# A change to a kernel

A Trainium2 kernel in Tile for eight cores. Each change is traced through the code before it is run; then its result is given, and at the end why.

## The inputs

From the reference program:

~~~python
D_MODEL = 1024
BATCH = 1
SEQ = 1024
DEPTH = 1
GLA_HEADS = 4
GLA_DK = 64
GLA_DV = 128
GLA_RANK = 16
GLA_TAU = 16.0
GLA_CHUNK = 16
DIFF_HEADS = 4
DIFF_DH = 64
DIFF_DV = 2 * DIFF_DH
Q_BLOCK = 128
ALIBI_MAX_BIAS = 8.0
D_FF = 2816
EPS = 1e-6
N_BRANCH = 2
N_MOD = 9
GLA_KW = GLA_HEADS * GLA_DK
GLA_VW = GLA_HEADS * GLA_DV
DIFF_QW = DIFF_HEADS * 2 * DIFF_DH
DIFF_VW = DIFF_HEADS * DIFF_DV
IN_SIZES = (GLA_KW, GLA_KW, GLA_VW, GLA_VW, GLA_RANK, DIFF_QW, DIFF_QW, DIFF_VW, N_BRANCH * D_MODEL)
IN_COLS = GLA_KW * 2 + GLA_VW * 2 + GLA_RANK + DIFF_QW * 2 + DIFF_VW + N_BRANCH * D_MODEL
kernel_name = "hybrid_gla_diffattn_macaron_adaln"
_drawn_inputs = setup_float32
def setup_float32(seed: int = 0) -> dict:
    key = jax.random.key(0)
    ks = jax.random.split(key, 24)
    L, D = DEPTH, D_MODEL
    nrm = jax.random.normal
    def gain(k, n):
        return 1.0 + 0.02 * nrm(k, (L, n), jnp.float32)
    return {
        "x": nrm(ks[0], (BATCH, SEQ, D), jnp.float32),
        "c": nrm(ks[1], (BATCH, D), jnp.float32),
        "w_ada": nrm(ks[2], (L, D, N_MOD * D), jnp.float32) * (0.5 * D ** -0.5),
        "b_ada": 0.02 * nrm(ks[3], (L, N_MOD * D), jnp.float32),
        "ffn1_norm": gain(ks[4], D),
        "ffn1_w_in": nrm(ks[5], (L, D, 2 * D_FF), jnp.float32) * D ** -0.5,
        "ffn1_w_out": nrm(ks[6], (L, D_FF, D), jnp.float32) * D_FF ** -0.5,
        "mix_norm": gain(ks[7], D),
        "w_in": nrm(ks[8], (L, D, IN_COLS), jnp.float32) * D ** -0.5,
        "gla_alpha_w2": nrm(ks[9], (L, GLA_RANK, GLA_KW), jnp.float32) * GLA_RANK ** -0.5,
        "gla_alpha_b": 0.1 * nrm(ks[10], (L, GLA_KW), jnp.float32),
        "gla_head_norm": gain(ks[11], GLA_DV),
        "diff_lq1": 0.1 * nrm(ks[12], (L, DIFF_DH), jnp.float32),
        "diff_lk1": 0.1 * nrm(ks[13], (L, DIFF_DH), jnp.float32),
        "diff_lq2": 0.1 * nrm(ks[14], (L, DIFF_DH), jnp.float32),
        "diff_lk2": 0.1 * nrm(ks[15], (L, DIFF_DH), jnp.float32),
        "diff_head_norm": gain(ks[16], DIFF_DV),
        "w_branch_a": nrm(ks[17], (L, GLA_VW, D), jnp.float32) * GLA_VW ** -0.5,
        "w_branch_b": nrm(ks[18], (L, DIFF_VW, D), jnp.float32) * DIFF_VW ** -0.5,
        "w_out": nrm(ks[19], (L, D, D), jnp.float32) * D ** -0.5,
        "ffn2_norm": gain(ks[20], D),
        "ffn2_w_in": nrm(ks[21], (L, D, 2 * D_FF), jnp.float32) * D ** -0.5,
        "ffn2_w_out": nrm(ks[22], (L, D_FF, D), jnp.float32) * D_FF ** -0.5,
        "final_norm": 1.0 + 0.02 * nrm(ks[23], (D,), jnp.float32),
    }
def setup_float32(seed=0):
    import zlib
    import numpy as np
    out = dict(_drawn_inputs(seed))
    spreads = {}
    factors = {'b_ada': 2.951,
     'ffn1_norm': 8.0,
     'mix_norm': 8.0,
     'gla_alpha_b': 8.0,
     'gla_head_norm': 23.342,
     'diff_lq1': 7.387,
     'diff_lk1': 3.125,
     'diff_lq2': 64.0,
     'diff_lk2': 6.233,
     'diff_head_norm': 64.0,
     'ffn2_norm': 30.442,
     'final_norm': 8.42}
    for name, (base, spread) in spreads.items():
        noise = np.random.default_rng([zlib.crc32(name.encode()), seed]).standard_normal(out[name].shape)
        drawn = base * np.exp(spread * noise) if base else spread * noise
        out[name] = __import__('jax').numpy.asarray(drawn.astype(out[name].dtype))
    for name, factor in factors.items():
        out[name] = (out[name] * factor).astype(out[name].dtype)
    return out
def setup_inputs():
    return {k: jnp.asarray(v).astype(jnp.bfloat16) for k, v in setup_float32(0).items()}
~~~

## The kernel

This version passes the check below. Parts that the changes do not touch are left out, as marked.

~~~python
import numpy as np
from concourse import mybir, bass
from concourse.libnrt import (
    TRN2_NUM_CORES_PER_NODE as NODE,
    PhysicalAddress,
    get_dma_mask_from_physical,
    logical_to_physical_core_id,
)
from concourse.kernels.custom_comms.operand import DstId, remote_transfer
BF = mybir.dt.bfloat16
HF = mybir.dt.float16
F32 = mybir.dt.float32
# ... lines 13 to 15 left out
G = [list(range(8))]
SYNC = mybir.DependencyInfo(mybir.DependencyClass.Sync, mybir.DependencyReason.DATA)
# ... lines 18 to 25 left out
    t = np.zeros((8, 16), np.float32)
    for r in range(8):
        h, z = r // 2, r % 2
        t[r, 0:8] = [1.0 if m < r else 0.0 for m in range(8)]
        t[r, 8] = float(z == 0)
        t[r, 9] = float(z == 1)
        t[r, 10] = 128.0 * z
        t[r, 11] = 8.0 * 2.0 ** (-8.0 * (h + 1) / 4.0)
    return t
def kernel(tc, ins, outs):
    nc = tc.nc
# ... lines 37 to 44 stand in the diff
            def mask(a, b):
                pa = logical_to_physical_core_id(base + a, arm.node_id_4, trn_type="TRN2")
                pb = logical_to_physical_core_id(base + b, arm.node_id_4, trn_type="TRN2")
                return pb, get_dma_mask_from_physical(pa, pb)
            d = dst_of(rank)
            if d is not None:
                pd, m = mask(rank, d)
                cc.remote_dma_fused(
                    [
                        remote_transfer(
                            dst_ids=[DstId(rid=arm.pa.rid, pnc=PhysicalAddress.from_phys(pd).pnc)],
                            dma_engine_mask=m,
                            remote_sem=sem.sem,
                            src=in_of(rank),
                            dst=out_of(rank),
# ... lines 60 to 102 stand in the diff
        tc.manual_schedule(),
    ):
        def big():
            return pp.tile([128, 2, 512], F32, name="big", tag="big", bufs=2)
        def sm(shape=(128, 512), dt=F32):
            return pp.tile(list(shape), dt, name="sm", tag="sm", bufs=4)
        def ring(shape):
            return sb.tile(list(shape), BF, name="w", tag="w", bufs=22)
        def s4(shape, dt=F32):
            return sb.tile(list(shape), dt, name="s4", tag="s4", bufs=4)
        def s2(shape, dt=BF):
            return sb.tile(list(shape), dt, name="s2", tag="s2", bufs=5)
        def st(n=8):
            return sb.tile([128, n], F32, name="st", tag="st", bufs=16)
        dmy = sb.tile([128, 8], F32, name="dmy")
        wada = ins["w_ada"]
        crow = sb.tile([8, 128], BF, name="crow")
        rows1 = sb.tile([24, 128], BF, name="rows1")
        rows2 = sb.tile([76, 128], BF, name="rows2")
# ... lines 122 to 124 left out
        S.dma_start(out=crow[:], in_=vec(ins["c"]))
        S.dma_start(out=rows1[0:8, :], in_=vec(ins["ffn1_norm"]))
        S.dma_start(out=rows1[8:24, :], in_=vec(ins["b_ada"], 0, 16))
        x2 = sb.tile([128, 2, 1024], BF, name="x2", tag="X4a")
        nc.sync.dma_start(out=x2[:, 0, :], in_=ins["x"][0, bass.ds(pid * 128, 128), :])
        adaA = sb.tile([128, 8, 256], BF, name="adaA", tag="X4c")
        adaA_dma = nc.sync.dma_start(out=adaA[:], in_=wada[0, :, bass.ds(pid * 256, 256)].rearrange("(k p) f -> p k f", p=128))
        nc.sync.dma_start(out=x2[:, 1, :], in_=ins["x"][0, bass.ds(nc.s_assert_within(pid * 128 + 128 - z * 256, 0, 896), 128), :])
        S.preload_act_table_set("silu_and_others")
        flow = []
        def ld(out, in_):
            n = out.shape[1]
            h = max(1, n // 2)
            for k in range(0, n, h):
# ... lines 139 to 146 stand in the diff
            c0 = max(0, c * 256 - 128)
            if c == 0:
                first = ring((128, 2, 8, 128))
                t = [first[:, 0], first[:, 1]]
            else:
                t = [ring((128, 8, 256))[:] for _ in range(2)]
            for gu in range(2):
                ld(out=t[gu], in_=W[0, :, bass.ds(z * 1408 + (gu * 2816 + c0), wd)].rearrange("(k p) f -> p k f", p=128))
            return t
        def load_rows(W, n):
            ts = []
            for c in range((n + 1) // 2):
# ... lines 159 to 161 left out
                ts.append(t)
            return ts
        def load_cols(W, c0, n):
            ts = []
            for c in range(0, n, 256):
                t = ring((128, 8, 256))
                ld(out=t[:], in_=W[0, :, c0 + c : c0 + c + 256].rearrange("(k p) f -> p k f", p=128))
                ts.append(t)
            return ts
        F1 = ins["ffn1_w_in"]
        f1i = [ffn_in_piece(F1, c) for c in range(2)]
        nc.sync.dma_start(out=rows2[0:8, :], in_=vec(ins["mix_norm"]))
        nc.sync.dma_start(out=rows2[8:16, :], in_=vec(ins["ffn2_norm"]))
        nc.sync.dma_start(out=rows2[16:72, :], in_=vec(ins["b_ada"], 16, 56))
        nc.sync.dma_start(out=rows2[72:74, :], in_=vec(ins["gla_alpha_b"]))
        nc.sync.dma_start(out=rows2[74:75, :], in_=vec(ins["gla_head_norm"]))
        nc.sync.dma_start(out=rows2[75:76, :], in_=vec(ins["diff_head_norm"]))
# ... lines 179 to 182 left out
        w2b = sb.tile([16, 256], BF, name="w2b")
        nc.sync.dma_start(out=w2b[:], in_=ins["gla_alpha_w2"][0, :, :])
        lqk = sb.tile([128, 4, 64], BF, name="lqk")
        for i, n in enumerate(("diff_lq1", "diff_lk1", "diff_lq2", "diff_lk2")):
            nc.sync.dma_start(out=lqk[:, i, :], in_=ins[n][0, :].partition_broadcast(128))
        adaB = []
        for i in range(4):
# ... lines 190 to 192 left out
            adaB.append(t)
        f1i += [ffn_in_piece(F1, c) for c in range(4, 6)]
        f1o = load_rows(ins["ffn1_w_out"], 11)
        ones = sb.tile([128, 128], BF, name="ones")
# ... lines 197 to 201 left out
        ident = sb.tile([128, 128], BF, name="ident")
        P.affine_select(out=ident[:], in_=ones[:], pattern=[[-1, 128]], compare_op=OP.is_equal, fill=0.0, base=0, channel_multiplier=1)
        identh = sb.tile([128, 128], HF, name="identh")
# ... lines 205 to 207 left out
        P.memset(ones16[:], 1)
        P.affine_select(out=cmask[:], in_=ones16[:], pattern=[[1, 128]], compare_op=OP.is_ge, fill=0.0, base=0, channel_multiplier=-1)
        def rstd(out, ssq, n, w):
            t = sb.tile([128, w], F32, name="rst%d" % w, tag="rst%d" % w, bufs=2)
            V.tensor_scalar(out=t[:], in0=ssq, scalar1=1.0 / n, scalar2=EPS, op0=OP.mult, op1=OP.add)
            P.tensor_tensor(out=out, in0=t[:], in1=mh[:, 0:w], op=OP.pow)
# ... lines 214 to 216 left out
        pc = sm((128, 8), BF)
        T.transpose(pc[:, 0:8], crow[:], ident[0:8, 0:8])
        cact = sb.tile([128, 8], HF, name="cact")
        S.activation(out=cact[:], in_=pc[:, 0:8], func=AF.Silu)
        ssx = st(3)
        junk = s2((128, 1024))
        S.activation(out=junk[:], in_=x2[:, 0, :], func=AF.Square, accum_out=ssx[:, 0:1])
        pc1 = sm((128, 24), BF)
        T.transpose(pc1[:, 0:24], rows1[:], ident[0:24, 0:24])
        warm = sm((128, 128))
        def warmup(n):
            for _ in range(n):
                T.matmul(warm[:, 0:128], ones[:], ones[:], start=True, stop=True)
        warmup(24)
        cols1 = sb.tile([128, 24], F32, name="cols1")
        V.tensor_copy(out=cols1[:], in_=pc1[:, 0:24])
        modc = sb.tile([128, 72], F32, name="modc")
        gA = sb.tile([128, 8, 2], F32, name="gA")
        gB = sb.tile([128, 8, 7], F32, name="gB")
        def ada(wt, nt, dst):
            pm = sm((128, 8))
            for t in range(nt):
                for k in range(8):
# ... lines 240 to 248 stand in the diff
                T.matmul(pm[:, t : t + 1], adaA[:, k, t * 128 : t * 128 + 128], cact[:, k : k + 1], start=(k == 0), stop=(k == 7))
        warmup(16)
        mine = sb.tile([128, 2], F32, name="mine2")
        V.tensor_copy(out=mine[:], in_=pm[:, 0:2])
        junk = s2((128, 1024))
        V.scalar_tensor_tensor(out=junk[:, 0:512], in0=x2[:, 1, 0:512], scalar=1.0, in1=x2[:, 1, 0:512], op0=OP.mult, op1=OP.mult, accum_out=ssx[:, 1:2])
        junk = s2((128, 1024))
        S.activation(out=junk[:, 0:512], in_=x2[:, 1, 512:1024], func=AF.Square, accum_out=ssx[:, 2:3])
        V.tensor_tensor(out=ssx[:, 1:2], in0=ssx[:, 1:2], in1=ssx[:, 2:3], op=OP.add)
        rx = st(2)
        t2_ = st(2)
        V.tensor_scalar(out=t2_[:, 0:2], in0=ssx[:, 0:2], scalar1=1.0 / 1024, scalar2=EPS, op0=OP.mult, op1=OP.add)
        with tc.collective(replica_groups=G, shared_outs=[gA[:]], sems=1) as cc:
            inc = cc.remote_dma_broadcast_einops(gA[:], mine[:], remote_sem=cc.sems[0], repeat="R p f -> S p R f")
            P.tensor_tensor(out=rx[:, 0:2], in0=t2_[:, 0:2], in1=mh[:, 0:2], op=OP.pow)
            cc.wait_inc(cc.sems[0], inc, acquire=[gA[:]])
        dgx = sb.tile([128, 2, 128], HF, name="dgx")
# ... lines 266 to 269 left out
        for d in range(8):
            for o in range(2):
                T.matmul(puv[d // 4][:, d % 4, o, :], x2[:, o, d * 128 : d * 128 + 128], dgx[:, o, :], start=True, stop=True)
        A1 = sb.tile([128, 8], F32, name="A1")
        V.tensor_tensor(out=modc[:, 0:16], in0=gA[:].rearrange("p a b -> p (a b)"), in1=cols1[:, 8:24], op=OP.add)
        V.scalar_tensor_tensor(out=A1[:], in0=modc[:, 8:16], scalar=1.0, in1=cols1[:, 0:8], op0=OP.add, op1=OP.mult)
        uT = sb.tile([128, 2, 8, 128], HF, name="uT", tag="uT")
        for d in range(8):
            src = puv[d // 4][:, d % 4, :, :]
            if d % 2 == 0:
# ... lines 280 to 285 stand in the diff
        w2 = sb.tile([16, 256], F32, name="w2")
        T8 = sb.tile([128, 1024], F32, name="T8", tag="X4b")
        P.iota(out=T8[:], pattern=[[1, 1024]], base=-768, channel_multiplier=-1, allow_small_or_imprecise_dtypes=True)
        P.tensor_scalar(out=T8[:], in0=T8[:], scalar1=tab[:, 10:11], scalar2=None, op0=OP.subtract)
        tm = s4((128, 1024))
        P.tensor_scalar(out=tm[:], in0=T8[:], scalar1=0.0, scalar2=-3e30, op0=OP.is_gt, op1=OP.mult)
        P.tensor_scalar(out=T8[:], in0=T8[:], scalar1=tab[:, 11:12], scalar2=None, op0=OP.mult)
        P.tensor_tensor(out=T8[:], in0=T8[:], in1=tm[:], op=OP.add)
        nm = sb.tile([128, 8], F32, name="nm")
        zz = sb.tile([128, 8], F32, name="zz")
# ... lines 296 to 299 left out
        def misc(ft):
            if ft == 2:
                pt = sm((128, 8, 128), BF)
# ... lines 303 to 305 left out
            if ft == 4:
                pc2 = sm((128, 76), BF)
# ... lines 308 to 311 left out
            if ft == 5:
# ... lines 313 to 318 left out
            if ft == 8:
                ada(adaB, 7, gB)
        def ffn_in_ft(uT, wi, dst, ft, toks, dt, scale):
            w = wi[(ft + 1) // 2]
            off = ((ft + 1) % 2) * 128 if ft else 0
            n = toks.stop - toks.start
            ps = sm((128, 2, n * 128))
            for gu in range(2):
                for k in range(8):
                    T.matmul(ps[:, gu, 0 : n * 128].rearrange("p (o t) -> p o t", o=n), w[gu][:, k, off : off + 128], uT[:, toks, k, :], start=(k == 0), stop=(k == 7))
            sg = sb.tile([128, n * 128], dt, name="sg", tag="sg", bufs=3)
            S.activation(out=sg[:], in_=ps[:, 0, 0 : n * 128], func=AF.Silu)
            a, b = sg[:], ps[:, 1, 0 : n * 128]
            if n == 1:
                a, b = [t.rearrange("p (b t) -> p b t", b=2) for t in (a, b)]
            V.scalar_tensor_tensor(out=dst, in0=a, scalar=scale, in1=b, op0=OP.mult, op1=OP.mult)
        for ft in range(11):
            ffn_in_ft(uT, f1i, aT[:, ft, :], ft, slice(0, 2), HF, 0.125)
            misc(ft)
        V.tensor_tensor(out=modc[:, 16:72], in0=gB[:].rearrange("p a b -> p (a b)"), in1=cols2[:, 16:72], op=OP.add)
# ... lines 339 to 345 left out
        V.tensor_scalar(out=gt3[:], in0=modc[:, 64:72], scalar1=0.5, scalar2=None, op0=OP.mult)
        V.scalar_tensor_tensor(out=A2[:], in0=modc[:, 32:40], scalar=1.0, in1=cols2[:, 0:8], op0=OP.add, op1=OP.mult)
        V.scalar_tensor_tensor(out=A3[:], in0=modc[:, 56:64], scalar=1.0, in1=cols2[:, 8:16], op0=OP.add, op1=OP.mult)
        WI = ins["w_in"]
        wdq = load_cols(WI, 1552, 512)
        wdk = load_cols(WI, 2064, 512)
        wdv = load_cols(WI, 2576, 512)
        wgqk = load_cols(WI, 0, 512)
        wga = sb.tile([128, 8, 16], BF, name="wga")
        nc.sync.dma_start(out=wga[:], in_=WI[0, :, 1536:1552].rearrange("(k p) f -> p k f", p=128))
# ... lines 356 to 363 stand in the diff
            for i in range(4):
                for k in range(nk):
                    T.matmul(ps[:, i, :], wt[k // 2][:, k % 2, (4 * c + i) * 128 : (4 * c + i) * 128 + 128], rhs(k), start=(k == 0), stop=(k == nk - 1))
            return ps
        for c in range(2):
            o = out_T(c, f1o, lambda k: aT[:, k, 128:256], 11)
            for i in range(4):
                S.activation(out=sendb[c][:, i, :], in_=o[:, i, :], func=AF.Copy, scale=gt1[:, 4 * c + i : 4 * c + i + 1])
        S.preload_act_table_set("natural_log_exp_and_others")
        S.activation(out=ls[:, 0:2], in_=ls[:, 0:2], func=AF.Exp)
        nlam = sb.tile([128, 1], F32, name="nlam")
        V.tensor_scalar(out=nlam[:], in0=ls[:, 1:2], scalar1=ls[:, 0:1], scalar2=LAM0, op0=OP.subtract, op1=OP.subtract)
        isc = sb.tile([128, 1], F32, name="isc")
        S.activation(out=isc[:], in_=nlam[:], func=AF.Abs)
        V.tensor_scalar(out=isc[:], in0=isc[:], scalar1=1.0, scalar2=None, op0=OP.add)
# ... lines 379 to 385 stand in the diff
            hA = s4((128, 8, 128))
            for i in range(8):
                V.tensor_scalar(out=hA[:, i, :], in0=hT[:, i, :], scalar1=A[:, i : i + 1], scalar2=None, op0=OP.mult)
            tmp = s4((128, 8, 128))
            for i in range(8):
                V.tensor_tensor(out=tmp[:, i, :], in0=hA[:, i, :], in1=r[:], op=OP.mult)
                if i in (4, 6, 7):
                    V.tensor_scalar(out=dst(i), in0=tmp[:, i, :], scalar1=B[:, i : i + 1], scalar2=None, op0=OP.add)
                else:
                    S.activation(out=dst(i), in_=tmp[:, i, :], func=AF.Identity, bias=B[:, i : i + 1])
        for i in range(8):
            if i % 4 == 0:
                po = out_T(i // 4, f1o, lambda k: aT[:, k, 0:128], 11)
            V.scalar_tensor_tensor(out=h1T[:, i, :], in0=po[:, i % 4, :], scalar=gt1[:, i : i + 1], in1=xT[:, i, :], op0=OP.mult, op1=OP.add)
        sq = s2((128, 8, 128))
        pssq = sm((128, 128))
        for g in range(2):
            gs_ = slice(4 * g, 4 * g + 4)
            V.tensor_tensor(out=h1T[:, gs_, :], in0=h1T[:, gs_, :], in1=recvb[g][:], op=OP.add)
            S.activation(out=sq[:, gs_, :], in_=h1T[:, gs_, :], func=AF.Square)
            for i in range(4 * g, 4 * g + 4):
                T.matmul(pssq[:, 0:128], ones[:], sq[:, i, :], start=(i == 0), stop=(i == 7))
# ... lines 408 to 414 stand in the diff
                for k in range(8):
                    T.matmul(ps[:, c, :], w[c // 2][:, k, (c % 2) * 128 : (c % 2) * 128 + 128], u2[:, k, :], start=(k == 0), stop=(k == 7))
            return ps
        def proj(w):
            ps = sm((128, 512))
            for c in range(2):
                for k in range(8):
                    T.matmul(ps[:, c * 256 : c * 256 + 256], u2[:, k, :], w[c][:, k, :], start=(k == 0), stop=(k == 7))
            return ps
        sv = [t[:].rearrange("p (h z) f -> p h z f", z=2) for t in srcA]
        def twice(i, c, ps):
            src = ps[:, 0:2, :].unsqueeze(2).to_broadcast([128, 2, 2, 128])
            if c == 0:
                S.activation(out=sv[i][:, 0:2], in_=src, func=AF.Copy)
            else:
                V.tensor_copy(out=sv[i][:, 2:4], in_=src)
        for i, w in enumerate((wdq, wdk)):
            for c in range(2):
                ps = sm((128, 2, 128))
                for a in range(2):
                    for k in range(8):
                        T.matmul(ps[:, a, :], w[c][:, k, a * 128 : a * 128 + 128], u2[:, k, :], start=(k == 0), stop=(k == 7))
                twice(i, c, ps)
        for c in range(2):
            ps = sm((128, 2, 128))
# ... lines 440 to 449 stand in the diff
            nb = 2 * j + 2
            sps = [big(), big()]
            for c in range(0, nb, 4):
                for i in range(2):
                    n = min(4, nb - c)
                    T.matmul(
                        sps[i][:, c // 4, 0 : n * 128].rearrange("p (b f) -> p b f", f=128),
                        qs[i * 64 : i * 64 + 64, j, :],
                        rcvA[1][i * 64 : i * 64 + 64, c : c + n, :],
                        start=True,
# ... lines 460 to 462 left out
        def soft_dve(j):
# ... lines 464 to 466 left out
            for i in range(2):
# ... lines 468 to 473 left out
                a["sp"].append(sp)
        def soft_act(j):
            a = att[j]
            n = a["nb"] * 128
            for i in range(2):
                p_ = s2((128, 1024))
                S.activation(out=p_[:, 0:n], in_=a["sp"][i][:, 0:n], func=AF.Exp, bias=a["m"][:, i : i + 1], accum_out=a["l"][:, i : i + 1])
                a["p"].append(p_)
        def diag(j):
# ... lines 483 to 486 left out
            dg = sb.tile([128, 2, 128], HF, name="dga", tag="dga", bufs=2)
# ... lines 488 to 490 left out
        def pat(j):
            a = att[j]
            nb = a["nb"]
            at = s2((128, 8, 128))
            for c in range(0, nb, 4):
                n = min(4, nb - c)
                ps = sm((128, 4, 128))
                for b in range(n):
                    for i in range(2):
                        T.matmul(ps[:, b, :], a["p"][i][:, (c + b) * 128 : (c + b) * 128 + 128], a["dg"][:, i, :], start=(i == 0), stop=(i == 1))
                S.activation(out=at[:, c : c + n, :], in_=ps[:, 0:n, :], func=AF.Copy)
            a["at"] = at
        def pv_(j):
            a = att[j]
            pod = sm((128, 128))
            a["o"] = pod[:, 0:128]
# ... lines 507 to 513 stand in the diff
            S.activation(out=junk[:], in_=att[j]["o"], func=AF.Square, scale=isc[:], accum_out=ss[:, 0:1])
            rd = st(1)
            rstd_act(rd[:, 0:1], ss[:, 0:1], 128)
            on = sb.tile([128, 128], HF, name="on", tag="on", bufs=2)
            V.tensor_scalar(out=on[:], in0=att[j]["o"], scalar1=rd[:, 0:1], scalar2=isc[:], op0=OP.mult, op1=OP.mult)
            att[j]["on"] = on
        def toB(j):
            ps = sm((128, 128), HF)
            T.transpose(ps[:, 0:128], att[j]["on"][:], identh[:])
            V.tensor_tensor(
                out=srcB[:, 2 * j : 2 * j + 2, :],
# ... lines 525 to 528 left out
        gtT = sb.tile([128, 16, 128], HF, name="gtT")
# ... lines 530 to 536 left out
        gq = sb.tile([128, 2, 128], HF, name="gq")
        gk = sb.tile([128, 2, 128], HF, name="gk")
        S.activation(out=gk[:], in_=ps[:, 2:4, :], func=AF.Copy)
        S.activation(out=gq[:], in_=ps[:, 0:2, :], func=AF.Copy, scale=0.125)
# ... lines 541 to 545 left out
        qv = rcvA[0][:].rearrange("p (j z) f -> p j z f", z=2)
# ... lines 547 to 551 left out
        la = sb.tile([128, 2, 128], F32, name="la", tag="k1", bufs=4)
        lmin = sb.tile([128, 2, 128], F32, name="lmin", tag="k1", bufs=4)
        lb = sb.tile([128, 2, 128], F32, name="lb")
        lx = sb.tile([128, 2, 128], F32, name="lx", tag="k1", bufs=4)
        for a in range(2):
            V.tensor_scalar(out=lx[:, a, :], in0=pla[:, a, :], scalar1=cols2[:, 72 + a : 73 + a], scalar2=None, op0=OP.add)
        S.activation(out=la[:], in_=lx[:], func=AF.Abs)
        V.tensor_scalar(out=lmin[:], in0=lx[:], scalar1=0.0, scalar2=None, op0=OP.min)
        S.activation(out=la[:], in_=la[:], func=AF.Exp, scale=-1.0)
        S.activation(out=la[:], in_=la[:], func=AF.Ln, bias=1.0)
        ps = proj(wgv)
        gv = sb.tile([128, 4, 128], HF, name="gv")
# ... lines 564 to 571 left out
        S.activation(out=gv[:], in_=ps[:].rearrange("p (h f) -> p h f", h=4), func=AF.Copy)
        ek = sb.tile([128, 2, 128], F32, name="ek", tag="k1", bufs=4)
        for a in range(2):
            S.activation(out=ek[:, a, :], in_=lb[:, a, :], func=AF.Exp, scale=-1.0 / 16, bias=bl16[:, a : a + 1])
        kh = sb.tile([128, 2, 128], HF, name="kh")
# ... lines 577 to 580 left out
        graw = sb.tile([128, 4, 128], HF, name="graw")
        pkt = sm((128, 2, 128), HF)
        for a in range(2):
            T.transpose(pkt[:, a, :], kh[:, a, :], identh[:])
        khT = sb.tile([128, 2, 128], HF, name="khT")
        V.tensor_copy(out=khT[:], in_=pkt[:, 0:2, :])
        S.activation(out=graw[:], in_=pr_[:], func=AF.Copy)
        kt = sb.tile([128, 2, 8, 128], BF, name="kt", tag="X4a")
        dks = []
        for a in range(2):
            dk_ = sb.tile([128, 8, 128], F32, name="dk_", tag="dk", bufs=2)
            P.tensor_tensor(
                out=dk_[:],
                in0=mid[:, a * 8 : a * 8 + 8].unsqueeze(2).to_broadcast([128, 8, 128]),
                in1=lb[:, a, :].unsqueeze(1).to_broadcast([128, 8, 128]),
                op=OP.subtract,
            )
            dks.append(dk_)
        pkv = sm((128, 2, 128))
        for h in range(4):
# ... lines 601 to 612 stand in the diff
        gates(0, "act")
        soft_act(2)
        pat(3)
        dq_ = sb.tile([128, 16, 16], F32, name="dq_", tag="k1", bufs=4)
        V.tensor_tensor(out=dq_[:], in0=lbs, in1=mid[:].unsqueeze(2).to_broadcast([128, 16, 16]), op=OP.subtract)
        S.activation(out=dq_[:], in_=dq_[:], func=AF.Exp, scale=1.0 / 16)
        qt = sb.tile([128, 2, 128], BF, name="qt")
        V.scalar_tensor_tensor(out=qt[:].rearrange("p a t -> p (a t)"), in0=dq_[:].rearrange("p a t -> p (a t)"), scalar=1e30, in1=gq[:].rearrange("p a t -> p (a t)"), op0=OP.min, op1=OP.mult)
        scores(1)
        pv_(3)
# ... lines 623 to 637 left out
        gates(2, "act")
        diag(0)
        headnorm(2)
        pv_(1)
        pat(0)
        toB(3)
        headnorm(1)
        toB(2)
        pv_(0)
        gates(3, "dve")
# ... lines 648 to 656 stand in the diff
        for h in range(4):
            a, hh = h // 2, h % 2
            r0 = hh * 64
            for i in range(8):
                T.matmul(psc[:, hh, a * 128 + i * 16 : a * 128 + i * 16 + 16], kt[r0 : r0 + 64, a, i, :], qt[r0 : r0 + 64, a, i * 16 : i * 16 + 16], start=True, stop=True)
        scm = sb.tile([128, 2, 2, 128], BF, name="scm")
        P.memset(scm[:], 0.0)
        qh = sb.tile([128, 2, 128], BF, name="qh")
        V.tensor_tensor(out=qh[:], in0=eq[:], in1=gq[:], op=OP.mult)
        cum = sb.tile([128, 2, 8], F32, name="cum")
        pre = st(2)
        wst = sb.tile([128, 2, 8], F32, name="wst")
        for a in range(2):
            bl = kvg[:, :, 128 + a]
# ... lines 671 to 677 left out
        S.activation(out=wst[:], in_=wst[:], func=AF.Exp, scale=1.0 / 16)
        for hh in range(2):
            V.copy_predicated(out=scm[:, hh], mask=cmask[:].unsqueeze(1).to_broadcast([128, 2, 128]), data=psc[:, hh, 0:256].rearrange("p (a t) -> p a t", a=2))
        stt = sb.tile([128, 2, 128], F32, name="stt", tag="k1", bufs=4)
        stb = sb.tile([128, 2, 128], BF, name="stb")
        for a in range(2):
            for r in range(7):
                kvr = kvg[:, r, 0:128].bitcast(BF)[:, a * 128 : a * 128 + 128]
# ... lines 686 to 698 left out
        for h in range(4):
            junk = sb.tile([128, 128], BF, name="junk", tag="junk", bufs=2)
            S.activation(out=junk[:], in_=ogv[h], func=AF.Square, accum_out=ssg[:, h : h + 1])
        rg = st(4)
        rstd_act(rg[:, 0:4], ssg[:, 0:4], 128)
        S.preload_act_table_set("silu_and_others")
        ogn = sb.tile([128, 4, 128], HF, name="ogn", tag="ogn")
        for h in range(4):
            V.tensor_scalar(out=ogn[:, h, :], in0=ogv[h], scalar1=rg[:, h : h + 1], scalar2=None, op0=OP.mult)
        gth = sb.tile([128, 4, 128], HF, name="gth", tag="gth")
        S.activation(out=gth[:], in_=graw[:], func=AF.Tanh, scale=0.5)
        S.activation(out=gtT[:, 0:8, :], in_=gtT[:, 0:8, :], func=AF.Tanh, scale=0.5)
        S.activation(out=gtT[:, 8:16, :], in_=gtT[:, 8:16, :], func=AF.Tanh, scale=0.5)
        V.scalar_tensor_tensor(out=gth[:], in0=gth[:], scalar=1.0, in1=graw[:], op0=OP.add, op1=OP.mult)
# ... lines 713 to 719 stand in the diff
        wo = load_rows(ins["w_out"], 8)
        f2i = [ffn_in_piece(ins["ffn2_w_in"], c) for c in range(6)]
        f2o = load_rows(ins["ffn2_w_out"], 11)
        fnb = sb.tile([128, 1024], BF, name="fnb")
        nc.sync.dma_start(out=fnb[:], in_=ins["final_norm"][:].partition_broadcast(128))
        def branch(w, yT, g, out_of):
            p = [sm((128, 4, 128)), sm((128, 4, 128))]
            for c in range(2):
                for d in range(4):
                    dd = 4 * c + d
                    for h in range(4):
                        T.matmul(p[c][:, d, :], w[h // 2][:, h % 2, dd * 128 : dd * 128 + 128], yT[:, h, :], start=(h == 0), stop=(h == 3))
# ... lines 732 to 738 stand in the diff
        mixT = s2((128, 8, 128))
        p = [sm((128, 4, 128)), sm((128, 4, 128))]
        for c in range(2):
            for d in range(4):
                dd = 4 * c + d
                for h in range(4):
                    T.matmul(p[c][:, d, :], wbb[h // 2][:, h % 2, dd * 128 : dd * 128 + 128], ybT[:, h, :], start=(h == 0), stop=(h == 3))
            gs_ = slice(4 * c, 4 * c + 4)
            V.scalar_tensor_tensor(out=t2[:, gs_, :], in0=gtT[:, 8 + 4 * c : 12 + 4 * c, :], scalar=1.0, in1=p[c][:], op0=OP.add, op1=OP.mult)
            V.tensor_tensor(out=mixT[:, gs_, :], in0=t1[:, gs_, :], in1=t2[:, gs_, :], op=OP.add)
        S.preload_act_table_set("natural_log_exp_and_others")
        h2T = sb.tile([128, 8, 128], F32, name="h2T", tag="X4b")
        sq = s2((128, 8, 128))
        pssq = sm((128, 128))
        for i in range(8):
            if i % 4 == 0:
                pw = out_T(i // 4, wo, lambda k: mixT[:, k, :], 8)
            V.scalar_tensor_tensor(out=h2T[:, i, :], in0=pw[:, i % 4, :], scalar=gt2[:, i : i + 1], in1=h1T[:, i, :], op0=OP.mult, op1=OP.add)
# ... lines 757 to 766 stand in the diff
        def misc2(ft):
            if ft == 1:
                V.tensor_copy(out=h2b[:], in_=h2T[:])
                ph = sm((128, 8, 128), BF)
                for d in range(8):
                    T.transpose(ph[:, d, :], h2b[:, d, :], ident[:])
                V.tensor_copy(out=h2t[:], in_=ph[:].rearrange("p a b -> p (a b)"))
            if ft in (3, 4):
                n = ft - 3
                pg = sm((128, 512))
                for d in range(4):
                    dg = sb.tile([128, 128], HF, name="dg", tag="dg", bufs=2)
                    V.tensor_scalar(out=dg[:], in0=identh[:], scalar1=gt3[:, n * 4 + d : n * 4 + d + 1], scalar2=None, op0=OP.mult)
                    T.matmul(pg[:, d * 128 : d * 128 + 128], ones[:], dg[:], start=True, stop=True)
                V.tensor_copy(out=g3b[:, n * 512 : n * 512 + 512], in_=pg[:])
# ... lines 782 to 794 stand in the diff
        for b in range(2):
            nc.sync.dma_start(out=h2m[:, b, :], in_=h2t[b * 64 : b * 64 + 64, :])
        O = outs[0][0].rearrange("(t s q b p) f -> b t q p s f", t=2, s=2, q=2, b=2)
        f3s = [sb.tile([64, 1024], F32, name="f3%d" % b, tag="s4", bufs=4) for b in range(2)]
        def mm2(b, n):
            sl = slice(n * 512, n * 512 + 512)
            po = sm((128, 512))
            for ft in range(11):
                T.matmul(po[:], aT2[:, ft, b, :, :], f2o[ft // 2][:, ft % 2, sl], start=(ft == 0), stop=(ft == 10))
            V.tensor_tensor(out=send2[b][64:128, sl], in0=po[64:128, :], in1=g3b[64:128, sl], op=OP.mult)
            V.tensor_tensor(out=f3s[b][:, sl], in0=po[0:64, :], in1=g3b[0:64, sl], op=OP.mult)
            V.tensor_tensor(out=f3s[b][:, sl], in0=f3s[b][:, sl], in1=h2m[:, b, sl], op=OP.add)
        ss2 = [st(2) for _ in range(2)]
        def half(b, n):
            sl = slice(n * 512, n * 512 + 512)
            V.tensor_tensor(out=f3s[b][:, sl], in0=f3s[b][:, sl], in1=recv2[b][n][:], op=OP.add)
            junk = s2((128, 1024))
            S.activation(out=junk[0:64, 0:512], in_=f3s[b][:, sl], func=AF.Square, accum_out=ss2[b][0:64, n : n + 1])
        def fin(b):
            f3, ss = f3s[b], ss2[b]
            V.tensor_tensor(out=ss[0:64, 0:1], in0=ss[0:64, 0:1], in1=ss[0:64, 1:2], op=OP.add)
            ro = st(1)
# ... lines 817 to 830 stand in the diff
        mm2(1, 0)
        half(0, 0)
        half(0, 1)
        fin(0)
        mm2(1, 1)
        swap2(1)
# ... lines 837 to 839 stand in the diff
~~~

## The check

Each version is built for the chip and then run in the instruction-level simulator with its race detector on. The run must end, and the outputs must be finite and agree with the reference within bounds. A version can fail by a data race, a semaphore race, a deadlock, NaN or inf, wrong values, a read of memory that it has not written, or a refusal by the build. The simulator fills memory that was never written with NaN and refuses most reads of bytes that still belong to an earlier tile. Tile gives a tile its slot at its first write; tiles of one tag take their slots in the order in which the code first writes them, while other ready work may be reordered; a deadlock over slots is found when the kernel is built.

## Change 1, to the kernel above

~~~diff
--- before.py
+++ after.py
@@ -37,8 +37,7 @@
     V, S, P, T = nc.vector, nc.scalar, nc.gpsimd, nc.tensor
     pid = nc.sync.partition_id()
     z = nc.sync.snap(pid % 2)
-    def put(cc, sem, dst_of, out_of, in_of):
-        got = []
+    def put(cc, sem, dst_of, out_of, in_of, acquire):
         for arm in tc.SwitchCoreId([mybir.EngineType.Pool], n=4 * NODE):
             rank = arm.logical % 8
             base = arm.logical - rank
@@ -60,43 +59,28 @@
                         )
                     ]
                 )
-            got.append((rank, sum(bin(mask(q, rank)[1]).count("1") for q in range(8) if dst_of(q) == rank and q != rank)))
-        return max(n for _, n in got)
-    def swap(outs_, srcs):
-        n = len(outs_)
-        with tc.collective(replica_groups=G, shared_outs=[o for o in outs_] + [dmy[:]], sems=n + 1) as cc:
-            passed = cc.remote_sem_update_broadcast(cc.sems[n]).ins
-            got = [put(cc, cc.sems[i], lambda r: r ^ 1, lambda r: outs_[i], lambda r: srcs[i]) for i in range(n)]
-            for i in range(n):
-                cc.wait_inc(cc.sems[i], got[i], acquire=[outs_[i]])
-            cc.wait_inc(cc.sems[n], passed.remote_sem_inc(), acquire=[dmy[:]])
-    def to_root(tiles, slot, src):
-        with tc.collective(replica_groups=G, shared_outs=[t[:] for t in tiles] + [dmy[:]], sems=2) as cc:
-            passed = cc.remote_sem_update_broadcast(cc.sems[1]).ins
-            for arm in tc.SwitchCoreId([mybir.EngineType.Pool], n=4 * NODE):
-                rank = arm.logical % 8
-                base = arm.logical - rank
-                def mask(a, b):
-                    pa = logical_to_physical_core_id(base + a, arm.node_id_4, trn_type="TRN2")
-                    pb = logical_to_physical_core_id(base + b, arm.node_id_4, trn_type="TRN2")
-                    return pb, get_dma_mask_from_physical(pa, pb)
-                if rank:
-                    pd, m = mask(rank, 0)
-                    cc.remote_dma_fused(
-                        [
-                            remote_transfer(
-                                dst_ids=[DstId(rid=arm.pa.rid, pnc=PhysicalAddress.from_phys(pd).pnc)],
-                                dma_engine_mask=m,
-                                remote_sem=cc.sems[0].sem,
-                                src=src,
-                                dst=slot(rank),
-                            )
-                        ]
-                    )
-                else:
-                    n = sum(bin(mask(q, 0)[1]).count("1") for q in range(1, 8))
-                    cc.wait_inc(cc.sems[0], n, acquire=[t[:] for t in tiles])
-            cc.wait_inc(cc.sems[1], passed.remote_sem_inc(), acquire=[dmy[:]])
+            n = sum(bin(mask(q, rank)[1]).count("1") for q in range(8) if dst_of(q) == rank and q != rank)
+            if n:
+                cc.wait_inc(sem, n, acquire=acquire)
+    class Link:
+        def __init__(self, bufs):
+            self.bufs = bufs
+            self.ctx = tc.collective(replica_groups=G, shared_outs=[b for g in bufs for b in (g if isinstance(g, list) else [g])] + [dmy[:]], sems=len(bufs) + 1)
+            self.cc = self.ctx.__enter__()
+            self.passed = self.cc.remote_sem_update_broadcast(self.cc.sems[-1]).ins
+        def cast(self, i, src, **how):
+            cc = self.cc
+            inc = cc.remote_dma_broadcast_einops(self.bufs[i], src, remote_sem=cc.sems[i], **how)
+            cc.wait_inc(cc.sems[i], inc, acquire=[self.bufs[i]])
+        def swap(self, i, src):
+            cc = self.cc
+            put(cc, cc.sems[i], lambda r: r ^ 1, lambda r: self.bufs[i], lambda r: src, [self.bufs[i]])
+        def close(self):
+            self.cc.wait_inc(self.cc.sems[-1], self.passed.remote_sem_inc(), acquire=[dmy[:]])
+            self.ctx.__exit__(None, None, None)
+        def to_root(self, i, slot, src):
+            cc = self.cc
+            put(cc, cc.sems[i], lambda r: 0 if r else None, slot, lambda r: src, self.bufs[i])
     with (
         tc.sbuf_pool(name="sb", bufs=1) as sb,
         tc.psum_pool(name="ps", bufs=1) as pp,
@@ -139,8 +123,9 @@
                 i = nc.sync.dma_start(out=out[:, k : k + h], in_=in_[:, k : k + h])
                 if len(flow) == 4:
                     tc.add_manual_dep(i.ins, adaA_dma.ins.name, SYNC, reason="dma window")
-                if len(flow) >= 3:
-                    tc.add_manual_dep(i.ins, flow[-3].ins.name, SYNC, reason="dma window")
+                win = 5 if len(flow) < 40 else 3
+                if len(flow) >= win:
+                    tc.add_manual_dep(i.ins, flow[-win].ins.name, SYNC, reason="dma window")
                 flow.append(i)
         def ffn_in_piece(W, c):
             wd = 256 if c else 128
@@ -240,9 +225,7 @@
                     T.matmul(pm[:, t : t + 1], wt[t // 2][:, k, (t % 2) * 128 : (t % 2) * 128 + 128], cact[:, k : k + 1], start=(k == 0), stop=(k == 7))
             mine = sb.tile([128, nt], F32, name="mine%d" % nt)
             V.tensor_copy(out=mine[:], in_=pm[:, 0:nt])
-            with tc.collective(replica_groups=G, shared_outs=[dst[:]], sems=1) as cc:
-                inc = cc.remote_dma_broadcast_einops(dst[:], mine[:], remote_sem=cc.sems[0], repeat="R p f -> S p R f")
-                cc.wait_inc(cc.sems[0], inc, acquire=[dst[:]])
+            link.cast(0, mine[:], repeat="R p f -> S p R f")
         pm = sm((128, 8))
         for t in range(2):
             for k in range(8):
@@ -280,6 +263,12 @@
                 V.tensor_scalar(out=uT[:, :, d, :], in0=src, scalar1=A1[:, d : d + 1], scalar2=modc[:, d : d + 1], op0=OP.mult, op1=OP.add)
             else:
                 S.activation(out=uT[:, :, d, :], in_=src, func=AF.Identity, scale=A1[:, d : d + 1], bias=modc[:, d : d + 1])
+        recvb = [sb.tile([128, 4, 128], HF, name="recvb%d" % i) for i in range(2)]
+        rcvA = [sb.tile([128, 8, 128], HF, name="rcvA%d" % i) for i in range(3)]
+        kvg = sb.tile([128, 8, 130], F32, name="kvg", tag="X4c")
+        rcvB = sb.tile([128, 8, 128], HF, name="rcvB")
+        u3p = sb.tile([128, 1, 8, 128], BF, name="u3p")
+        link = Link([gB[:], recvb[0][:], recvb[1][:], rcvA[0][:], rcvA[1][:], rcvA[2][:], kvg[:], rcvB[:], u3p[:, 0]])
         xT = sb.tile([128, 8, 128], BF, name="xT", tag="Y3")
         aT = sb.tile([128, 11, 256], HF, name="aT", tag="aT6")
         cols2 = sb.tile([128, 76], F32, name="cols2")
@@ -356,8 +345,7 @@
         wgv = load_cols(WI, 512, 512)
         wgr = load_cols(WI, 1024, 512)
         wgt = [load_cols(WI, 3088 + i * 512, 512) for i in range(4)]
-        sendb = [sb.tile([128, 4, 128], HF, name="sendb%d" % i) for i in range(2)]
-        recvb = [sb.tile([128, 4, 128], HF, name="recvb%d" % i) for i in range(2)]
+        sendb = [sb.tile([128, 4, 128], HF, name="sendb%d" % i, tag="sb%d" % i) for i in range(2)]
         h1T = sb.tile([128, 8, 128], F32, name="h1T")
         def out_T(c, wt, rhs, nk):
             ps = sm((128, 4, 128))
@@ -379,7 +367,8 @@
         lw = sb.tile([128, 2], F32, name="lw")
         V.reciprocal(out=lw[:, 0:1], in_=isc[:])
         V.tensor_tensor(out=lw[:, 1:2], in0=lw[:, 0:1], in1=nlam[:], op=OP.mult)
-        swap([t[:] for t in recvb], [t[:] for t in sendb])
+        for g in range(2):
+            link.swap(1 + g, sendb[g][:])
         def normed(hT, pssq, A, B, dst):
             r = sb.tile([128, 128], F32, name="rT", tag="rT", bufs=2)
             rstd_act(r[:], pssq[:, 0:128], 1024)
@@ -408,7 +397,6 @@
         u2 = sb.tile([128, 8, 128], HF, name="u2", tag="Y1")
         normed(h1T, pssq, A2, modc[:, 24:32], lambda i: u2[:, i, :])
         srcA = [sb.tile([128, 8, 128], HF, name="srcA%d" % i, tag="srcA%d" % i) for i in range(3)]
-        rcvA = [sb.tile([128, 8, 128], HF, name="rcvA%d" % i) for i in range(3)]
         def proj_T(w, n=4):
             ps = sm((128, 4, 128))
             for c in range(n):
@@ -440,10 +428,8 @@
             for k in range(8):
                 T.matmul(ps[:].rearrange("p a f -> p (a f)"), u2[:, k, :], wdv[c][:, k, :], start=(k == 0), stop=(k == 7))
             twice(2, c, ps)
-        with tc.collective(replica_groups=G, shared_outs=[t[:] for t in rcvA], sems=3) as cc:
-            incs = [cc.remote_dma_broadcast_einops(rcvA[i][:], srcA[i][:], remote_sem=cc.sems[i], rearrange="R p S f -> S p R f") for i in range(3)]
-            for i in range(3):
-                cc.wait_inc(cc.sems[i], incs[i], acquire=[rcvA[i][:]])
+        for i in range(3):
+            link.cast(3 + i, srcA[i][:], rearrange="R p S f -> S p R f")
         qs = sb.tile([128, 4, 128], HF, name="qs")
         att = {}
         def scores(j):
@@ -507,7 +493,6 @@
             for b in range(a["nb"]):
                 T.matmul(a["o"], a["at"][:, b, :], rcvA[2][:, b, :], start=(b == 0), stop=(b == a["nb"] - 1))
         srcB = sb.tile([128, 8, 128], HF, name="srcB", tag="srcA0")
-        rcvB = sb.tile([128, 8, 128], HF, name="rcvB", tag="srcA1")
         def headnorm(j):
             ss = st(1)
             junk = sb.tile([128, 128], BF, name="junk", tag="junk", bufs=2)
@@ -601,12 +586,9 @@
             a, hh = h // 2, h % 2
             T.matmul(pkv[hh * 64 : hh * 64 + 64, a, :], khT[:, a, hh * 64 : hh * 64 + 64], gv[:, h, :], start=True, stop=True)
         kvs = sb.tile([128, 130], F32, name="kvs")
-        kvg = sb.tile([128, 8, 130], F32, name="kvg", tag="X4c")
         V.tensor_copy(out=kvs[:, 0:128].bitcast(BF).rearrange("p (a f) -> p a f", a=2), in_=pkv[:, 0:2, :])
         V.tensor_copy(out=kvs[:, 128:130], in_=lb[:, :, 127])
-        with tc.collective(replica_groups=G, shared_outs=[kvg[:]], sems=1) as cc:
-            inc = cc.remote_dma_broadcast_einops(kvg[:], kvs[:], remote_sem=cc.sems[0], repeat="R p f -> S p R f")
-            cc.wait_inc(cc.sems[0], inc, acquire=[kvg[:]])
+        link.cast(6, kvs[:], repeat="R p f -> S p R f")
         scores(2)
         diag(3)
         soft_dve(2)
@@ -648,9 +630,7 @@
         headnorm(0)
         toB(1)
         toB(0)
-        with tc.collective(replica_groups=G, shared_outs=[rcvB[:]], sems=1) as cc:
-            inc = cc.remote_dma_broadcast_einops(rcvB[:], srcB[:], remote_sem=cc.sems[0], rearrange="R p S f -> S p R f")
-            cc.wait_inc(cc.sems[0], inc, acquire=[rcvB[:]])
+        link.cast(7, srcB[:], rearrange="R p S f -> S p R f")
         eq = sb.tile([128, 2, 128], F32, name="eq", tag="k1", bufs=4)
         S.activation(out=eq[:], in_=lb[:], func=AF.Exp, scale=1.0 / 16)
         psc = big()
@@ -713,7 +693,7 @@
         pyt = sm((128, 4, 128), HF)
         for h in range(4):
             T.transpose(pyt[:, h, :], ogn[:, h, :], identh[:])
-        yaT = sb.tile([128, 4, 128], BF, name="yaT")
+        yaT = sb.tile([128, 4, 128], BF, name="yaT", tag="sb0")
         V.scalar_tensor_tensor(out=yaT[:], in0=pyt[:], scalar=ggl[:], in1=gth[:], op0=OP.mult, op1=OP.mult)
         wba = load_rows(ins["w_branch_a"], 4)
         wbb = load_rows(ins["w_branch_b"], 4)
@@ -732,7 +712,7 @@
                 V.scalar_tensor_tensor(out=out_of(c), in0=gtT[:, g + 4 * c : g + 4 * c + 4, :], scalar=1.0, in1=p[c][:], op0=OP.add, op1=OP.mult)
         t1 = s4((128, 8, 128))
         branch(wba, yaT, 0, lambda c: t1[:, 4 * c : 4 * c + 4, :])
-        ybT = sb.tile([128, 4, 128], HF, name="ybT")
+        ybT = sb.tile([128, 4, 128], HF, name="ybT", tag="sb1")
         rv = rcvB[:].rearrange("p (h z) f -> p h z f", z=2)
         V.tensor_tensor(out=ybT[:], in0=rv[:, :, 0, :], in1=rv[:, :, 1, :], op=OP.add)
         t2 = s4((128, 8, 128))
@@ -757,10 +737,11 @@
             S.activation(out=sq[:, i, :], in_=h2T[:, i, :], func=AF.Square)
         for i in range(8):
             T.matmul(pssq[:, 0:128], ones[:], sq[:, i, :], start=(i == 0), stop=(i == 7))
-        uT3 = sb.tile([128, 2, 8, 128], BF, name="uT3", tag="uT")
+        uT3 = sb.tile([128, 1, 8, 128], BF, name="uT3", tag="uT")
         normed(h2T, pssq, A3, modc[:, 48:56], lambda i: uT3[:, 0, i, :])
         S.preload_act_table_set("silu_and_others")
-        swap([uT3[:, 1]], [uT3[:, 0]])
+        link.swap(8, uT3[:, 0])
+        link.close()
         h2b = s2((128, 8, 128))
         h2t = sb.tile([128, 1024], BF, name="h2t", tag="Y4")
         g3b = sb.tile([128, 1024], F32, name="g3b", tag="dk", bufs=2)
@@ -782,13 +763,14 @@
         aT2 = sb.tile([128, 11, 2, 2, 64], BF, name="aT2", tag="aT6")
         for o in range(2):
             for ft in range(11):
-                ffn_in_ft(uT3, f2i, aT2[:, ft, :, o, :], ft, slice(o, o + 1), BF, 1.0)
+                ffn_in_ft((uT3, u3p)[o], f2i, aT2[:, ft, :, o, :], ft, slice(0, 1), BF, 1.0)
                 if o == 0:
                     misc2(ft)
         og = [[ring((128, 2, 1024)) for _ in range(2)] for _ in range(2)]
         for b in range(2):
-            for t in og[b]:
-                P.memset(t[:], 0.0)
+            P.memset(og[b][0][:, 1:2, :], 0.0)
+            P.memset(og[b][0][64:128, 0:1, :], 0.0)
+            P.memset(og[b][1][:], 0.0)
         send2 = [sb.tile([128, 1024], BF, name="send2%d" % b, tag="Y1" if b else "Y3") for b in range(2)]
         recv2 = [[sb.tile([64, 512], BF, name="recv2%d%d" % (b, n), tag=("srcA1", "srcA2", "gth", "ogn")[2 * b + n]) for n in range(2)] for b in range(2)]
         h2m = sb.tile([64, 2, 1024], BF, name="h2m", tag="X4c")
@@ -817,14 +799,18 @@
             t = st(1)
             V.tensor_scalar(out=t[0:64, 0:1], in0=ss[0:64, 0:1], scalar1=1.0 / 1024, scalar2=EPS, op0=OP.mult, op1=OP.add)
             P.tensor_tensor(out=ro[0:64, 0:1], in0=t[0:64, 0:1], in1=mh[0:64, 0:1], op=OP.pow)
-            yo = og[b][0][0:64, 0, :]
+            yo = s2((128, 1024))[0:64, :]
             V.scalar_tensor_tensor(out=yo, in0=f3[:], scalar=ro[0:64, 0:1], in1=fnb[0:64, :], op0=OP.mult, op1=OP.mult)
-            to_root(og[b], lambda r: og[b][r // 4][(r % 2) * 64 : (r % 2) * 64 + 64, (r // 2) % 2, :], yo)
+            tail.to_root(4 + b, lambda r: og[b][r // 4][(r % 2) * 64 : (r % 2) * 64 + 64, (r // 2) % 2, :], yo)
+            nc.sync.dma_start(out=O[b, 0, 0][:, 0], in_=yo)
             for t in range(2):
                 for q in range(2):
-                    nc.sync.dma_start(out=O[b, t, q], in_=og[b][t][q * 64 : q * 64 + 64, :, :])
+                    s0 = 0 if t or q else 1
+                    nc.sync.dma_start(out=O[b, t, q][:, s0:2], in_=og[b][t][q * 64 : q * 64 + 64, s0:2, :])
         def swap2(b):
-            swap([t[:] for t in recv2[b]], [send2[b][64:128, n * 512 : n * 512 + 512] for n in range(2)])
+            for n in range(2):
+                tail.swap(2 * b + n, send2[b][64:128, n * 512 : n * 512 + 512])
+        tail = Link([recv2[b][n][:] for b in range(2) for n in range(2)] + [[t[:] for t in og[b]] for b in range(2)])
         mm2(0, 0)
         mm2(0, 1)
         swap2(0)
@@ -837,3 +823,4 @@
         half(1, 0)
         half(1, 1)
         fin(1)
+        tail.close()
~~~

### Trace

1. The hunks in order:
   - `put` gains `acquire` and waits inside each core arm; `swap` and `to_root` go, and `Link` holds one collective open with `len(bufs) + 1` semaphores.
   - `ld` gets a window of 5 for the first 40 loads, then 3.
   - `ada` uses `link.cast(0, ...)`.
   - `recvb`, `rcvA`, `kvg` (tag X4c), `rcvB` (now untagged) and `u3p` (new) are declared before the first `Link`, which has nine buffers and ten semaphores.
   - `sendb` gets tags `sb0`/`sb1`, shared later with `yaT`/`ybT`.
   - The exchanges become `link.swap(1..2)`, `link.cast(3..5)`, `cast(6)`, `cast(7)` and `swap(8)`, then `link.close()`.
   - `uT3` shrinks to one token block, with the partner half in `u3p`.
   - The `og` memsets leave out one block; `yo` moves to tag `s2`; the output is stored in pieces.
   - A second `Link`, `tail`, has six entries and seven semaphores.

2. `put` counts. For a swap, rank 0 has `dst_of(0) = 1` and sends; its n counts q = 1 alone, the bits of `mask(1, 0)`. Rank 5 sends to 4 and counts q = 4; rank 7 sends to 6 and counts q = 6. Formerly the maximum over ranks was waited on by all; now each rank waits for exactly what its own sender's mask supplies. For `to_root`, rank 0 has None, sends nothing, and sums q = 1..7. Ranks 1..7 send to 0 and get n = 0, so no wait is traced. That matches the removed `to_root`.

3. Can the wait directly after the send block a pair? Rank 2 sends on index 1 to rank 3 and then waits; rank 3 does likewise. Each send precedes its own wait in the arm, so neither send needs the other's wait. Index 2 follows in the same way. No cycle.

4. Semaphore indices. In the first link, gB is 0, recvb 1 and 2, rcvA 3 to 5, kvg 6, rcvB 7, u3p 8, and `passed` is `sems[-1]` = 9. The calls use 0, then `1 + g`, then `3 + i`, 6, 7 and 8: each once. In `tail`, recv2 is 0..3 by `2 * b + n`, og is `4 + b`, and passed is 6. Within each link, no index carries two exchanges. Before `close`, every receiver has waited for all its data increments; `close` then waits for the broadcast made at entry.

5. Could a peer write early, now that buffers are shared long before use? Each buffer is received once. `kvg` shares X4c with `adaA`, whose reads are the `pm` matmuls traced before `Link`. The declared order in X4c is adaA, kvg, h2m, and h2m is loaded after the last kvg reads and after `link.close()`. `rcvB` no longer borrows the srcA1 slot, so it cannot collide with `srcA[1]`, which is written after the link opens. The shared list covers all nine buffers, so readiness is declared for them at the same point.

6. The removed ends of the separate collectives: does any source get overwritten while still being sent? `sendb[0]` yields its slot to `yaT`. The partner waits on recvb, then builds h1T, u2 and srcA from it, and casts srcA. This core waits on rcvA before attention, and `yaT` is written much later. Arrival at the partner implies the source was read, and Pool's `cast(3..5)` waits stand between. `ybT` on `sb1` is behind the same chain and also behind rcvB.

7. `srcB` reuses srcA0 while the link is open. The broadcast names `srcA[0][:]` as its source, and the tile's release depends on all its accessors, the broadcast among them. The earlier version already put srcB in that slot after that broadcast. What the builder does for the sender's completion while the context remains open is not printed; no printed line shows that dependency removed.

8. Pool progress. Pool now performs each cast and its wait in code order, as before: `cast(0)` in `misc(8)`, the swaps after sendb, then casts 3 to 5. For i = 0 Pool waits for all peers' srcA0 before sending srcA1. All peers run the same order, and srcA1 depends only on u2, which no Pool wait of this group feeds. For the root, `to_root(4)` waits for seven yo blocks. Rank 1's yo(0) needs rank 0's `swap2(0)`, issued earlier; no rank needs rank 0's later `swap2(1)` for its yo(0). `swap2(1)` then follows on everyone. No cycle.

9. `u3p` shapes. `swap(8)` writes `u3p[:, 0]`, [128, 8, 128], from `uT3[:, 0]`, both BF. With o = 0 the FFN reads `uT3[:, 0:1, k, :]`; with o = 1 it reads `u3p[:, 0:1, k, :]`; n = 1 in each. The old index 1 no longer occurs in the printed reads. The o = 1 pass follows the acquire.

10. Is the unwritten block `og[b][0][0:64, 0]` ever read? Memsets cover `og[b][0][:, 1]`, `og[b][0][64:128, 0]` and all of `og[b][1]`. Slots by rank: 1 → tile 0, rows 64:128, s 0; 2 → rows 0:64, s 1; 3 → rows 64:128, s 1; 4 to 7 → tile 1. Rank 0's slot is the gap. The stores for t = q = 0 use `s0 = 1`, and all others use 0:2, so the gap is not read. `O[b, 0, 0][:, 0]` is filled from `yo`, where rank 0 has t = s = q = 0: correct placement. On ranks 1 to 7 og stays at finite zeros.

11. Are the memsets ordered before remote data? They precede `tail`, whose shared list includes both tiles of each og pair, so readiness follows them. Non-root ranks have no acquire, but nobody writes there. The Trainium skill's DMA page says a dependent DMA must wait on the earlier one's semaphore; root's stores follow `wait_inc` with `acquire` of both og tiles.

12. `yo` in `s2`, five slots. After yo(0) come the junk tiles of half(1,0) and half(1,1), then yo(1). The tile's release depends on all its accessors, so its send and its store cannot meet a rewrite. Vector writes 64 partitions of SBUF: legal.

13. Load window. At length 4 the adaA dependency is added; at 5 the sixth load waits on `flow[0]`; at 39 on `flow[34]`; at 40 on `flow[37]`. All edges point backwards.

14. Space. Added: rcvB 2048 bytes and u3p 2048 bytes. Saved: yaT and ybT, 1024 each. The uT tag keeps its size from the first uT. Net growth is 2 KiB per partition. Several tiles lie in left-out lines, so a total cannot be formed. The semaphore total of 10, then 7, is small against the 256 on the core that the Trainium skill's overview gives, of which some are reserved.

15. Weighing: no fault stands on the printed lines. The riskiest new access is the store from `og` with an unwritten block; `s0 = 0 if t or q else 1` closes it. Next is source reuse under the open link, closed for `sendb` by the srcA exchange. The remaining doubt is space and builder treatment of a long-open collective. The forecast is that the version passes.

Verdict before the run: it passes the check (chance of passing: 80 in 100).

### Result

The version passed the check.

## Why change 1 passed

A near version deadlocked:

~~~text
concourse.bass_interp.DeadlockException: Deadlock detected!
 Core 6 deadlocked waiting for Sem97 (barrier_Pool_Activation_PE_DVE_SP_release), sem=0 is_ge 1 in instruction I-14541
 Core 6 deadlocked waiting for Sem106 (collective_5_88), sem=16 is_ge 96 in instruction I-26361
~~~

From that version to this one:

~~~diff
--- before.py
+++ after.py
@@ -38,6 +38,5 @@
     pid = nc.sync.partition_id()
     z = nc.sync.snap(pid % 2)
-    def put(cc, sem, dst_of, out_of, in_of):
-        got = []
+    def put(cc, sem, dst_of, out_of, in_of, acquire):
         for arm in tc.SwitchCoreId([mybir.EngineType.Pool], n=4 * NODE):
             rank = arm.logical % 8
@@ -61,6 +60,7 @@
                     ]
                 )
-            got.append((rank, sum(bin(mask(q, rank)[1]).count("1") for q in range(8) if dst_of(q) == rank and q != rank)))
-        return max(n for _, n in got)
+            n = sum(bin(mask(q, rank)[1]).count("1") for q in range(8) if dst_of(q) == rank and q != rank)
+            if n:
+                cc.wait_inc(sem, n, acquire=acquire)
     class Link:
         def __init__(self, bufs):
@@ -75,6 +75,5 @@
         def swap(self, i, src):
             cc = self.cc
-            n = put(cc, cc.sems[i], lambda r: r ^ 1, lambda r: self.bufs[i], lambda r: src)
-            cc.wait_inc(cc.sems[i], n, acquire=[self.bufs[i]])
+            put(cc, cc.sems[i], lambda r: r ^ 1, lambda r: self.bufs[i], lambda r: src, [self.bufs[i]])
         def close(self):
             self.cc.wait_inc(self.cc.sems[-1], self.passed.remote_sem_inc(), acquire=[dmy[:]])
@@ -82,6 +81,5 @@
         def to_root(self, i, slot, src):
             cc = self.cc
-            n = put(cc, cc.sems[i], lambda r: 0 if r else None, slot, lambda r: src)
-            cc.wait_inc(cc.sems[i], n, acquire=self.bufs[i])
+            put(cc, cc.sems[i], lambda r: 0 if r else None, slot, lambda r: src, self.bufs[i])
     with (
         tc.sbuf_pool(name="sb", bufs=1) as sb,
~~~

The place most likely to break was the gather to rank 0. `put` now announces inside each arm: `n = sum(bin(mask(q, rank)[1]).count("1") for q in range(8) if dst_of(q) == rank and q != rank)`, then `if n:` and `cc.wait_inc(sem, n, acquire=acquire)`. With `dst_of` equal to `lambda r: 0 if r else None`, only rank 0 has a nonzero n. As called here, `wait_inc` itself executes nothing. A dependent after the join waits for the largest total over the arms, and the join pads the arms that announced less.

The near version returned `max(n for _, n in got)` and announced it after the arms, on every core: `cc.wait_inc(cc.sems[i], n, acquire=self.bufs[i])`. Cores 1 to 7 receive nothing on that slot and no join pads it, yet every announced count must be met by the end of the kernel.

Core 6 stuck at sem=16, wanting 96, fits this. Likely 16 is left from an earlier broadcast on the reused semaphore (eight senders adding 2 each), and the missing 80 is rank 0's total; the message does not name the slot. The Pool barrier line is likely a consequence.

The deciding rule comes from the tools' source, and the message agrees with it.

On a chip. No chip run of this version is shown, and a pass in the simulator leaves that open.

The trace in hindsight. Step 2 decided it: "Ranks 1..7 send to 0 and get n = 0, so no wait is traced". It did not add that the join pads those cores, and step 15 ranked the `og` gap above this. Two sentences miss the same padding. Step 2 says "now each rank waits for exactly what its own sender's mask supplies", but a dependent after the join waits for the largest total over the arms, which padding lets every core reach. Step 11 says "Non-root ranks have no acquire", but their stores from `og` come after the join and wait for that padded total.

False steps share one premise. Step 3, "Each send precedes its own wait in the arm": `wait_inc` holds no engine, so no such wait exists. Step 4, "every receiver has waited for all its data increments": `wait_inc` itself holds no engine; later readers or writers of acquired buffers wait, and so does the end of the kernel; `close` too only announces its count, so "`close` then waits for the broadcast made at entry" is false as well. Step 6, "Pool's `cast(3..5)` waits stand between": none do. Step 8, "Pool waits for all peers' srcA0 before sending srcA1": it does not, and neither does Pool perform "each cast and its wait in code order" or hold at `to_root(4)` for seven yo blocks.

The pass settles, for the checker, the space and long-open-collective doubts of steps 7 and 14, which rested on unseen lines or builder behaviour.

To carry over. When waits move into or out of per-core arms, check for each core that the count announced on it equals what its senders deliver, or that a join pads it; a maximum announced after the arms hangs cores that receive nothing.
